# A change to a kernel

A Trainium2 kernel in Tile. Each change is traced through the code before it is run; then its result is given, and at the end why.

## The inputs

From the reference program:

~~~python
D_MODEL = 1024
BATCH = 1
SEQ = 256
DEPTH = 2
GRID_W = 64
CTX_LEN = 256
D_CONV = D_MODEL // 4
CONV_K = 3
D_GMLP = D_MODEL // 4
GMLP_GROUPS = 4
GMLP_CHUNK = 128
HEAD_DIM = 64
N_HEADS = D_MODEL // 128
N_KV_HEADS = N_HEADS // 4
Q_PER_KV = N_HEADS // N_KV_HEADS
WINDOW = 128
ATT_BLOCK = 128
ROPE_BASE = 10000.0
N_BRANCH = 3
D_FF_DENSE = ((8 * D_MODEL // 3) + 255) // 256 * 256
N_EXPERTS = 8
TOP_K = 2
D_FF_EXPERT = 7 * D_MODEL // 2
N_DENSE = (DEPTH + 1) // 2
N_MOE = DEPTH // 2
EPS = 1e-6
NEG_INF = -1e30
OFF_CONV = 0
OFF_GMLP = OFF_CONV + 3 * D_CONV
OFF_Q = OFF_GMLP + 2 * D_GMLP
OFF_K = OFF_Q + N_HEADS * HEAD_DIM
OFF_V = OFF_K + N_KV_HEADS * HEAD_DIM
OFF_GATE = OFF_V + N_KV_HEADS * HEAD_DIM
D_IN = OFF_GATE + N_BRANCH * D_MODEL
KV_W = N_KV_HEADS * HEAD_DIM
kernel_name = "hybrid_parallel_conv_gmlp_swa_moe_dit"
_drawn_inputs = setup_inputs
def setup_inputs(seed: int = 0) -> dict:
    key = jax.random.key(seed)
    ks = jax.random.split(key, 24)
    f32 = jnp.float32
    def nrm(k, shape, scale):
        return jax.random.normal(k, shape, f32) * scale
    D = D_MODEL
    return {
        "x": nrm(ks[0], (BATCH, SEQ, D), 1.0),
        "c": nrm(ks[1], (BATCH, D), 1.0),
        "ctx": nrm(ks[2], (BATCH, CTX_LEN, D), 1.0),
        "c_ctx": nrm(ks[3], (D,), 1.0),
        "w_mod": nrm(ks[4], (DEPTH, D, 6 * D), 0.5 * D ** -0.5),
        "b_mod": nrm(ks[5], (DEPTH, 6 * D), 0.01),
        "norm1_g": 1.0 + nrm(ks[6], (DEPTH, D), 0.05),
        "norm2_g": 1.0 + nrm(ks[7], (DEPTH, D), 0.05),
        "w_in": nrm(ks[8], (DEPTH, D, D_IN), D ** -0.5),
        "conv_w": nrm(ks[9], (DEPTH, CONV_K, D_CONV), CONV_K ** -0.5),
        "gmlp_ws": nrm(ks[10], (DEPTH, GMLP_GROUPS, GMLP_CHUNK, GMLP_CHUNK), GMLP_CHUNK ** -0.5),
        "gmlp_b": 1.0 + nrm(ks[11], (DEPTH, GMLP_GROUPS, GMLP_CHUNK), 0.05),
        "attn_sink": nrm(ks[12], (DEPTH, N_HEADS), 0.5),
        "w_br_conv": nrm(ks[13], (DEPTH, D_CONV, D), D_CONV ** -0.5),
        "w_br_gmlp": nrm(ks[14], (DEPTH, D_GMLP, D), D_GMLP ** -0.5),
        "w_br_attn": nrm(ks[15], (DEPTH, N_HEADS * HEAD_DIM, D), (N_HEADS * HEAD_DIM) ** -0.5),
        "w_out": nrm(ks[16], (DEPTH, D, D), D ** -0.5),
        "ffn_w_gu": nrm(ks[17], (N_DENSE, D, 2 * D_FF_DENSE), D ** -0.5),
        "ffn_w_d": nrm(ks[18], (N_DENSE, D_FF_DENSE, D), D_FF_DENSE ** -0.5),
        "moe_router": nrm(ks[19], (N_MOE, D, N_EXPERTS), D ** -0.5),
        "moe_w_gu": nrm(ks[20], (N_MOE, N_EXPERTS, D, 2 * D_FF_EXPERT), D ** -0.5),
        "moe_w_d": nrm(ks[21], (N_MOE, N_EXPERTS, D_FF_EXPERT, D), D_FF_EXPERT ** -0.5),
        "final_norm_g": 1.0 + nrm(ks[22], (D,), 0.05),
    }
def setup_inputs(seed=0):
    import zlib
    import numpy as np
    out = dict(_drawn_inputs(seed))
    spreads = {}
    factors = {'ctx': 11.53, 'gmlp_b': 4.459, 'attn_sink': 50.546}
    for name, (base, spread) in spreads.items():
        noise = np.random.default_rng([zlib.crc32(name.encode()), seed]).standard_normal(out[name].shape)
        drawn = base * np.exp(spread * noise) if base else spread * noise
        out[name] = __import__('jax').numpy.asarray(drawn.astype(out[name].dtype))
    for name, factor in factors.items():
        out[name] = (out[name] * factor).astype(out[name].dtype)
    return out
~~~

## The kernel

This version passes the check below. Parts that the changes do not touch are left out, as marked.

~~~python
import math
from contextlib import ExitStack
import numpy as np
import concourse.bass as bass
import concourse.tile as tile
from concourse import mybir
from concourse._compat import with_exitstack
F32 = mybir.dt.float32
F32R = mybir.dt.float32r
BF16 = mybir.dt.bfloat16
I32 = mybir.dt.int32
U32 = mybir.dt.uint32
AF = mybir.ActivationFunctionType
OP = mybir.AluOpType
D = 1024
KD = 8
NT = 512
NX = 256
# ... lines 19 to 22 left out
NE = 8
FE = 3584
NS = FE // 512
SLOTS = 192
# ... lines 27 to 42 left out
class Chunk:
    def __init__(self, ap, cols, pool=16):
        self.ap, self.cols, self.pool = ap, cols, pool
        self.raw = self.hi = self.lo = None
class Stream:
    def __init__(self, nc, chunks):
        self.nc, self.chunks = nc, chunks
# ... lines 50 to 52 left out
        self.held = []
# ... lines 54 to 58 left out
    def dma(self):
        while self.n_dma < len(self.chunks) and self.raw_slots:
            c = self.chunks[self.n_dma]
# ... lines 62 to 65 left out
    def conv_high(self):
        c = self.ready = self.chunks[self.n_conv]
        pool, th, _ = self.pair_slots[0]
        c.hi = pool.tile([128, 2048], F32R, name=th)
        self.nc.scalar.copy(c.hi[:, :c.cols], c.raw[:, :c.cols])
    def conv(self, upto):
        while self.n_conv < min(upto, len(self.chunks)) and self.pair_slots:
            c = self.chunks[self.n_conv]
            pool, th, tl = c.pair = self.pair_slots.pop(0)
            n = c.cols
            if self.ready is not c:
                c.hi = pool.tile([128, 2048], F32R, name=th)
            c.lo = pool.tile([128, 2048], F32R, name=tl)
            if self.ready is c:
                self.ready = None
            else:
                self.nc.scalar.copy(c.hi[:, :n], c.raw[:, :n])
            m = n * (16 - c.pool) // 16
            for eng, a, b in ((self.nc.vector, 0, m), (self.nc.gpsimd, m, n)):
                if a < b:
                    eng.tensor_tensor(c.lo[:, a:b], c.raw[:, a:b], c.hi[:, a:b].bitcast(F32), op=OP.subtract)
            self.raw_slots.append(c.slot)
            self.n_conv += 1
            self.dma()
    def take(self, n=1):
        self.pair_slots += [c.pair for c in self.held]
        self.conv(self.n_take + n)
        got = self.chunks[self.n_take:self.n_take + n]
        self.held = list(got)
# ... lines 95 to 97 left out
    def free(self, c):
        self.held.remove(c)
        self.pair_slots.append(c.pair)
        self.conv(self.n_take + self.lead)
@with_exitstack
def backbone_kernel(ctx, tc, xT, small, const, moe_const, gmw, gmb, modk, modd, wa, wg2, wg4, wo, fgu, fd, mgu, mdn, fing, out):
    nc = tc.nc
    ctx.enter_context(tc.manual_schedule())
    glob = ctx.enter_context(tc.tile_pool(name="glob", bufs=1))
    layer_stack = ExitStack()
    body = layer_stack.enter_context(tc.tile_pool(name="body", bufs=1, side="right"))
    ps = layer_stack.enter_context(tc.tile_pool(name="ps", bufs=1, space=bass.MemoryType.PSUM))
    def psum(tag):
        bufs = {"mm": 3, "sc": 2, "tp": 2, "pv": 1}[tag]
        return ps.tile([128, 512], F32, name=tag, bufs=bufs)
    mm = nc.tensor.matmul
# ... lines 114 to 128 left out
    sv = {n: sml[:, a:b] for n, (a, b) in SM.items()}
    def mixer_chunks(l):
        p = 8 if l else 16
        res = [Chunk(wa[l, j], 2048, 0 if l == 0 and j == 1 else p) for j in range(5)]
        res += [Chunk(wa[l, 5], 2048, p)]
        res += [Chunk(wg2[l, 8 + j], 1280, p) for j in range(8)]
        res += [Chunk(wa[l, j], 2048, p) for j in range(6, 8)]
        res += [Chunk(wg2[l, j], 1280, p) for j in range(8)]
        res += [Chunk(wg4[l, j], 1536, p) for j in range(8)]
        return res + [Chunk(wo[l, j], 2048, 0) for j in range(4)]
    chunks = mixer_chunks(0)
    for hf in range(2):
# ... lines 141 to 151 stand in the diff
        if not mod_rows:
            mod_rows.append(rawp.tile([128, 2048], F32, name="mraw").rearrange("p (t k) -> p t k", t=2))
        while loads[0] < min(upto, 2 * len(mod_order)):
            l, j = mod_order[loads[0] // 2]
            t = loads[0] % 2
            nc.sync.dma_start(mod_rows[0][:, t], modd[l * 24 + j][:, t * 1024:(t + 1) * 1024])
            loads[0] += 1
    def columns(w, l, i, vs, bias=0.0):
        for v in vs:
            for h in range(2):
                o = (modv if h else mcol)[:, l, v, i:i + 1]
                nc.vector.tensor_tensor_reduce(scr(), w[:, h * 512:(h + 1) * 512], crows[:, v, h * 512:(h + 1) * 512],
                                               scale=1.0, scalar=mcol[:, l, v, i:i + 1] if h else bias,
                                               op0=OP.mult, op1=OP.add, accum_out=o)
    def mod_piece(n, t, v, last):
# ... lines 167 to 169 left out
        loads[1] += last
    mod_order = [(0, j) for j in range(8, 24)] + [(1, j) for j in range(24)]
    background = []
    for n, (l, j) in enumerate(mod_order):
        nv = 2 if l == 0 or j < 8 else 1
        background += [lambda n=n, t=t, v=v, last=v == nv - 1: mod_piece(n, t, v, last) for t in range(2) for v in range(nv)]
    done = [0]
    def bg(n):
        for _ in range(min(n, len(background))):
# ... lines 179 to 197 left out
    st = Stream(nc, chunks)
    rawp = ctx.enter_context(tc.tile_pool(name="rawp", bufs=1))
# ... lines 200 to 202 left out
    front = front_stack.enter_context(tc.tile_pool(name="front", bufs=1, side="right"))
    crow_stack = ExitStack()
    crows = crow_stack.enter_context(tc.tile_pool(name="crows", bufs=1, side="right")).tile([128, 2, D], F32, name="crows")
    def scr(dt=F32):
        return front.tile([128, 512], dt, name="scr", bufs=10)
    def tiny(n=8, dt=F32):
        return glob.tile([128, n], dt, name="tiny", bufs=24)
    def rsqrt(nv, n):
        y, t = tiny(), tiny()
        nc.vector.tensor_scalar(y[:, :n].bitcast(I32), nv.bitcast(I32), -0.5, MAGIC, op0=OP.mult, op1=OP.add)
        for _ in range(3):
# ... lines 214 to 221 left out
    mkp = mk_stack.enter_context(tc.tile_pool(name="mkp", bufs=1))
    mkt = []
    def load_mk(j):
        mkt.append(mkp.tile([128, 2048], F32, name="mk", bufs=5))
        nc.sync.dma_start(mkt[j], modk[j])
    def square(k, n, pool=KD - 2):
        s = scr()
        dst = sq_acc[:, :n] if k == 0 else s[:, :n]
        nc.scalar.activation(dst, x[:, k, :n], AF.Square)
# ... lines 231 to 233 left out
    def silu(dst, src, t):
        nc.scalar.activation(t, src, AF.Tanh, scale=0.5)
        nc.vector.scalar_tensor_tensor(t, t, 1.0, src, op0=OP.add, op1=OP.mult)
        nc.vector.tensor_scalar(dst, t, 0.5, None, op0=OP.mult)
# ... lines 238 to 249 left out
    for g in range(4):
        p = psum("mm" if g < 3 else "sc")
        for i in range(4):
            v, kk = divmod(4 * g + i, KD)
            mm(p[:, i * 128:(i + 1) * 128], cTv[:, kk, v:v + 1].to_broadcast([128, 128]), ident, start=True, stop=True)
        cp.append(p)
# ... lines 256 to 259 left out
    for g in range(4):
        nc.scalar.copy(crows.rearrange("p v k -> p (v k)")[:, g * 512:(g + 1) * 512], cp[g])
    def inv_rms(nt, then=None):
        ss = psum("pv")
        for i in range(nt):
            mm(ss[:, i:i + 1], sq_acc[:, i * 128:(i + 1) * 128], ones[:, 0:1], start=True, stop=True)
# ... lines 266 to 344 left out
    def prod(p, wh, wl, ah, al, ks, n, first=True, last=True):
# ... lines 346 to 352 left out
    def block2(c, nn, acts=None, ks=range(KD), p=None):
# ... lines 354 to 356 left out
        for k in ks:
            for i in range(2):
                prod(p[i], lambda k: h[:, k, i * 128:i * 128 + 128], lambda k: g[:, k, i * 128:i * 128 + 128], ah, al, [k], nn,
                     first=k == 0, last=k == KD - 1)
        return p
    def mixer(l, kv, extra=()):
# ... lines 363 to 367 left out
        mp = mix_stack.enter_context(tc.tile_pool(name=f"mix{l}", bufs=1))
        mix = mp.tile([128, KD, n], F32, name="mix")
        q = {}
        yh, yl = {}, {}
# ... lines 372 to 384 left out
        def block(c, col, width, nn, acts=None):
# ... lines 386 to 401 left out
        for j in range(2):
            c = st.take()
            for i in range(2):
# ... lines 405 to 408 left out
                if j == 0 and i == 0:
# ... lines 410 to 416 left out
                    pt = psum("tp")
# ... lines 418 to 424 left out
        def att_q(j):
# ... lines 426 to 429 left out
            src = q[t][:, s * NX:(s + 1) * NX]
# ... lines 431 to 449 left out
        def att_b(j):
# ... lines 451 to 453 left out
            mx, nm, den, es = tiny(), tiny(), tiny(), tiny()
            if s == 0:
                p = [scr(), scr()]
                for i in range(2):
                    nc.vector.tensor_tensor_reduce(p[i], u["s"][i], mask[:, i, :], scale=0.125, scalar=-1e30, op0=OP.add, op1=OP.max,
                                                   accum_out=mx[:, i:i + 1])
# ... lines 460 to 463 left out
            else:
# ... lines 465 to 469 left out
                for i in range(2):
                    nc.scalar.activation(p[:, i * NX:(i + 1) * NX], sc[:, i, :], AF.Exp, bias=nm[:, i:i + 1], scale=0.125,
                                         accum_out=den[:, i:i + 1])
# ... lines 473 to 479 left out
        def att_c(j):
# ... lines 481 to 484 left out
            for g in range(nk // 2):
                pt = psum("tp")
# ... lines 487 to 496 left out
        def att_d(j):
# ... lines 498 to 503 left out
            if t not in yh:
                yh[t] = mp.tile([128, n], F32R, name="q", bufs=5)
                yl[t] = mp.tile([128, n], F32R, name="yl", bufs=4)
# ... lines 507 to 527 left out
        for g in range(ns):
            pg = psum("mm")
            for i in range(2):
                o = pg[:, i * NX:(i + 1) * NX]
                ts = slice((2 * g + i) * 128, (2 * g + i + 1) * 128)
# ... lines 533 to 560 left out
        for i in range(2):
            p = block(c, i * 128, 128, n)
            cc.append(mp.tile([128, n], F32, name="cc", bufs=2))
# ... lines 564 to 582 left out
        def gate_pass(kb, ah, al, first, ticks):
            for d in range(KD):
# ... lines 585 to 590 left out
                tg = scr()
# ... lines 592 to 643 left out
        for j in range(4):
# ... lines 645 to 647 left out
            for i in range(2):
                p = pp[i] if pp else block(c, i * 128, 128, n, acts)
                d = 2 * j + i
                for s in range(ns):
                    xs = x[:, d, s * NX:(s + 1) * NX]
                    nc.vector.scalar_tensor_tensor(xs, p[:, s * NX:(s + 1) * NX], mcolumn(l, s, 2, d), xs, op0=OP.mult, op1=OP.add)
# ... lines 654 to 657 left out
    def gelu2(p, n):
        s, t = scr(), scr()
        nc.scalar.activation(s[:, :n], p[:, :n], AF.Square)
# ... lines 661 to 679 left out
    fp = ffn_stack.enter_context(tc.tile_pool(name="ffn", bufs=1))
    for hf in range(2):
        ah, al = {}, {}
        for f in range(11):
# ... lines 684 to 687 left out
            if hf == 0 and f == 0:
                for k in range(KD):
                    for i, p in enumerate((pg, pu)):
                        prod(p, lambda k: h[:, k, i * 128:i * 128 + 128], lambda k: g[:, k, i * 128:i * 128 + 128], fh, fl, [k], NT,
                             first=k == 0, last=k == KD - 1)
            else:
                for i, p in enumerate((pg, pu)):
# ... lines 695 to 701 left out
            ah[f] = fp.tile([128, NT], F32R, name="ah", bufs=12)
            al[f] = fp.tile([128, NT], F32R, name="al", bufs=12)
            nc.scalar.copy(ah[f], t)
            nc.vector.tensor_tensor(al[f], t, ah[f].bitcast(F32), op=OP.subtract)
# ... lines 706 to 710 left out
        for d in range(8):
# ... lines 712 to 715 left out
            for s in range(2):
                xs = x[:, d, s * NX:(s + 1) * NX]
                nc.vector.scalar_tensor_tensor(xs, p[:, s * NX:(s + 1) * NX], mcolumn(0, s, 5, d), xs, op0=OP.mult, op1=OP.add)
# ... lines 719 to 725 left out
    pre = ctx.enter_context(tc.tile_pool(name="pre", bufs=1))
    mst = pre.tile([128, 256], F32, name="mst")
    nc.sync.dma_start(mst, moe_const)
    ltri, slots = mst[:, 0:128], mst[:, 128:256]
# ... lines 730 to 743 left out
    norm(1, NT, 0, 1, after=step)
# ... lines 745 to 747 left out
    nc.vector.tensor_tensor(rts, rt, modv[:, 1, 0, 32:40, None].to_broadcast([128, KD, 8]), op=OP.mult)
    rows = []
    def spread(i, g):
        p = psum("mm")
        for k in range(4):
            mm(p[:, k * 128:(k + 1) * 128], mcolumn(1, 0, i, 4 * g + k).to_broadcast([128, 128]), ident, start=True, stop=True)
        o = len(rows)
        rows.append(x[:, 2 * o:2 * o + 2, NX:])
        nc.scalar.copy(rows[o], p.rearrange("p (a b) -> p a b", a=2))
    def router_shift():
        p = psum("mm")
        for k in range(KD):
            mm(p[:, 0:8], mcolumn(1, 0, 3, k).to_broadcast([128, 128]), rt[:, k, :], start=k == 0, stop=k == KD - 1)
        nc.scalar.copy(rtc, p[:, 0:8])
# ... lines 762 to 770 stand in the diff
    rank = mo.tile([128, 2, 8], F32, name="rank")
    rank_h = mo.tile([128, 2, 8], F32, name="rank_h")
    cnt = mo.tile([128, 25], I32, name="cnt")
    none = mo.tile([128, 8], BF16, name="none")
    before, every = [scr(BF16)[:, 0:128] for _ in range(2)]
    nc.gpsimd.memset(none, 0.0)
    nc.gpsimd.memset(every, 1.0)
    nc.gpsimd.tensor_copy(before, ltri)
    pl = [psum("sc"), psum("sc")]
    def router(k):
# ... lines 781 to 784 left out
    ss = psum("pv")
    for i in range(2):
        mm(ss[:, i:i + 1], sq_acc[:, i * 128:(i + 1) * 128], ones[:, 0:1], start=True, stop=True)
    for k in range(3, KD):
        router(k)
    v = tiny()
    nc.vector.tensor_scalar(v[:, :2], ss[:, :2], -0.5 / D, -0.5 * EPS, op0=OP.mult, op1=OP.add)
    r = rsqrt(v[:, :2], 2)
    tms = {}
    quarters = [(0, 0), (1, 0), (0, 1), (1, 1)]
    def token_turn(n):
        i, g = quarters[n]
        p = tms[i, g] = psum("mm" if n < 3 else "tp")
        for k in range(4):
            nc.tensor.transpose(p[:, k * 128:(k + 1) * 128], x[:, 4 * g + k, i * 128:(i + 1) * 128], ident)
# ... lines 800 to 814 stand in the diff
    v8, fi, fh, oh, w = [mo.tile([128, 2, 8], F32, name=nm) for nm in ("v8", "fi", "fh", "oh", "wt")]
    for i in range(2):
        nc.vector.scalar_tensor_tensor(lg[:, i, :], pl[i][:, 0:8], r[:, i:i + 1], rtc, op0=OP.mult, op1=OP.add)
    for i in range(2):
        nc.vector.max(v8[:, i, :], lg[:, i, :])
    for i in range(2):
        nc.vector.max_index(i8[:, i, :], v8[:, i, :], lg[:, i, :])
    nc.vector.tensor_copy(fi[:, :, 0:2], i8[:, :, 0:2])
    where = slots[:, None, 0:8].to_broadcast([128, 2, 8])
    first, second = (fi[:, :, n:n + 1].to_broadcast([128, 2, 8]) for n in range(2))
    nc.vector.tensor_tensor(fh, where, first, op=OP.is_equal)
    nc.vector.tensor_tensor(oh, where, second, op=OP.is_equal)
# ... lines 827 to 837 left out
    nc.vector.tensor_scalar(rank, sel, -4096.0, 4096.0, op0=OP.mult, op1=OP.add)
    count, full = tiny(), tiny()
    nc.vector.tensor_tensor(rank, rank, prk[:, 0:16].rearrange("p (i e) -> p i e", i=2), op=OP.add)
    nc.vector.tensor_copy(count, prk[:, 16:24])
    nc.vector.tensor_scalar(full, prk[:, 16:24], 64.0, None, op0=OP.is_gt)
    nc.vector.scalar_tensor_tensor(rank_h, full[:, None, :].to_broadcast([128, 2, 8]), -128.0, rank, op0=OP.mult, op1=OP.add)
    token_scale(2)
    token_scale(3)
    g2r = mo.tile([128, D], F32, name="g2r")
    for g in range(2):
        p = psum("sc")
        for k in range(4):
            mm(p[:, k * 128:(k + 1) * 128], mcolumn(1, 0, 5, 4 * g + k).to_broadcast([128, 128]), ident, start=True, stop=True)
        nc.scalar.copy(g2r[:, g * 512:(g + 1) * 512], p)
    front_stack.close()
    layer_stack.close()
    mp = ctx.enter_context(tc.tile_pool(name="moe2", bufs=1, side="right", reuse_waits="tile"))
    pm = ctx.enter_context(tc.tile_pool(name="pm", bufs=1, space=bass.MemoryType.PSUM, reuse_waits="tile"))
    st.add_pairs(mp, ("w3",))
    st.lead = 4
    PG, PU, PO, PT = [pm.tile([128, 512], F32, name=nm) for nm in ("PG", "PU", "PO", "PT")]
    PY, PYO = [pm.tile([128, 2, 512], F32, name=nm) for nm in ("PY", "PYO")]
    X = {}
    post, items, pieces = [], [], []
    def run_post():
        while post:
            post.pop(0)()
    def item(bank):
        f = items.pop(0) if items else None
        if f is not None:
            f(bank)
# ... lines 869 to 923 stand in the diff
                    nc.vector.scalar_tensor_tensor(ts[b], p[:, b, :], gs[:, j:j + 1], g2r[:, bs], op0=OP.mult, op1=OP.mult)
                    nc.scalar.copy(yh[:, bs], ts[b])
# ... lines 926 to 941 stand in the diff
                go(False, 0, "Y", True)
            with c2.Else():
# ... lines 944 to 950 stand in the diff
    def modes(e, full, both, half, bank=None):
        with tc.If(full_[e] > 0) as c:
            full()
            if both is not None:
                with tc.If(half_[e] > 0) as c2:
                    both()
                if bank is not None:
                    with c2.Else():
                        idle(bank)
        with c.Else():
            half()
# ... lines 962 to 970 stand in the diff
    nc.vector.tensor_tensor(half, half, full, op=OP.subtract)
    nc.vector.tensor_copy(cnt[:, 8:16], full)
    nc.vector.tensor_scalar(half, half, 1.0, None, op0=OP.add)
    nc.vector.tensor_reduce(most[:, 0:1], count, axis=mybir.AxisListType.X, op=OP.max)
    nc.vector.tensor_copy(cnt[:, 16:24], half)
    nc.vector.tensor_copy(cnt[:, 24:25], most[:, 0:1])
    for d in range(KD):
        prep_x(0, d, (PU, PT, PO, PYO[:, 0])[d % 4])
        run_post()
    nc.vector.tensor_tensor(w[:, :, 0:1], v8[:, :, 1:2], v8[:, :, 0:1], op=OP.subtract)
    nc.scalar.activation(w[:, :, 1:2], w[:, :, 0:1], AF.Exp)
    nc.vector.tensor_scalar(w[:, :, 2:3], w[:, :, 1:2], 1.0, None, op0=OP.add)
    nc.vector.reciprocal(w[:, :, 3:4], w[:, :, 2:3])
    nc.vector.tensor_tensor(w[:, :, 4:5], w[:, :, 1:2], w[:, :, 3:4], op=OP.mult)
    nc.vector.tensor_tensor(gates, fh, w[:, :, 3:4].to_broadcast([128, 2, 8]), op=OP.mult)
    nc.vector.tensor_tensor(oh, oh, w[:, :, 4:5].to_broadcast([128, 2, 8]), op=OP.mult)
    nc.vector.tensor_tensor(gates, gates, oh, op=OP.add)
    def turn(src):
        for k in range(4):
            nc.tensor.transpose(PT[:, k * 128:(k + 1) * 128], src[:, k * 128:(k + 1) * 128], ident)
    def turn_o(src, bank):
        for k in range(4):
            nc.tensor.transpose(bank[:, k * 64:(k + 1) * 64], src[0:64, k * 128:(k + 1) * 128], ident[0:64, 0:64])
    def turned(e):
        hh, hl, hs = [mp.tile([128, 4, 128], F32R, name=nm) for nm in ("hh", "hl", "hs")]
        def full():
            nc.scalar.copy(hh.rearrange("p a b -> p (a b)"), PT)
            nc.vector.tensor_tensor(hl.rearrange("p a b -> p (a b)"), PT, hh.rearrange("p a b -> p (a b)").bitcast(F32), op=OP.subtract)
        def half(bank, to):
            p = bank[:, 0:256].rearrange("p (a b) -> p a b", a=4)
            nc.scalar.copy(to[:, :, 0:64], p)
            nc.vector.tensor_tensor(to[:, :, 64:128], p, to[:, :, 0:64].bitcast(F32), op=OP.subtract)
        modes(e, full, None, lambda: half(PT, hh))
        return hh, hl, hs, half
    def two_chunks(e, go, go_o, dst, dst_o, bank, more=None, then=None):
        cs = st.take(2)
        run_post()
        piece()
        for j in range(2):
            def both():
                go_o(j, cs[j], dst_o)
                if j == 0 and more is not None:
                    more()
            modes(e, lambda: go(j, cs[j], dst), both, lambda: go_o(j, cs[j], dst, True), dst_o)
            if j == 0:
                if then is not None:
                    then()
                st.free(cs[0])
                run_post()
        item(bank)
    def expert_products(e, p, more=None, then=None):
        xe = X[e]["x"]
        def views(c):
            return [a.rearrange("p (k c) -> p k c", k=4) for a in (c.hi, c.lo)]
        def go(j, c, p):
            h, l = views(c)
            for k in range(4):
                kk = 4 * j + k
                xh, xl = xe[:, kk, 0:128], xe[:, kk, 256:384]
                mm(p, xh, h[:, k, :], start=kk == 0, stop=False)
                mm(p, xl, h[:, k, :], start=False, stop=False)
                mm(p, xh, l[:, k, :], start=False, stop=kk == 7)
        def go_o(j, c, p, alone=False):
            for k in range(4):
                kk = 4 * j + k
                for n, w in enumerate(views(c)):
                    mm(p, xe[:, kk, 128:256], w[:, k, :], start=kk == 0 and n == 0, stop=kk == 7 and n == 1)
# ... lines 1038 to 1043 stand in the diff
            h, l = views(c)
# ... lines 1045 to 1060 stand in the diff
        nc.vector.tensor_tensor(dst[0:64], dst[0:64], p[0:64], op=OP.add)
# ... lines 1062 to 1088 stand in the diff
            post.append(lambda: got.setdefault("h", turned(d)))
# ... lines 1090 to 1096 stand in the diff
            expert_products(e, PG)
            tg, to, uo = moe_scr("tg", 1), moe_scr("to"), moe_scr("uo", 1)
            def full():
                nc.scalar.activation(tg, PG, AF.Tanh, scale=0.5)
                nc.vector.scalar_tensor_tensor(tg, tg, 1.0, PG, op0=OP.add, op1=OP.mult)
            modes(e, full, lambda: whole(uo, PO), lambda: whole(uo, PG))
            def gate():
                with tc.If(half_[e] > 0):
                    nc.scalar.activation(to[0:64], uo[0:64], AF.Tanh, scale=0.5)
# ... lines 1106 to 1112 stand in the diff
            modes(e, lambda: nc.vector.tensor_tensor(tg, tg, PU, op=OP.mult), lambda: last(PO), lambda: last(PU))
        else:
            run_post()
            rest()
        if n > 0:
# ... lines 1118 to 1145 stand in the diff
            nc.sync.dma_start(w, src)
            return w.rearrange("p (a c) -> p a c", c=512)
        for s in range(NS):
            for g, p in enumerate((PG, PU)):
                for j in range(2):
                    w = load(mgu[e, s, 2 * g + j])
                    for k in range(4):
                        mm(p[0:64, :], xs[:, 4 * j + k, :], w[:, k, :], start=j == 0 and k == 0, stop=j == 1 and k == 3)
            tg = moe_scr("tg", 1)
            nc.scalar.activation(tg[0:64], PG[0:64], AF.Tanh, scale=0.5)
            nc.vector.scalar_tensor_tensor(tg[0:64], tg[0:64], 1.0, PG[0:64], op0=OP.add, op1=OP.mult)
            nc.vector.tensor_tensor(tg[0:64], tg[0:64], PU[0:64], op=OP.mult)
            for k in range(4):
                nc.tensor.transpose(PT[:, k * 64:(k + 1) * 64], tg[0:64, k * 128:(k + 1) * 128], ident[0:64, 0:64])
            h = mp.tile([128, 4, 64], F32, name="hs")
            nc.vector.tensor_copy(h.rearrange("p a b -> p (a b)"), PT[:, 0:256])
            for j in range(2):
                w = load(mdn[e, s, j])
                for f in range(2):
                    for b in range(2):
                        mm(PY[0:64, b, :], h[:, 2 * j + f, :], w[:, 2 * f + b, :], start=s == 0 and j == 0 and f == 0, stop=s == NS - 1 and j == 1 and f == 1)
        y = [moe_scr(nm, 1) for nm in ("tg", "uo")]
        for g in range(2):
            nc.vector.tensor_scalar(y[g][0:64], PY[0:64, g, :], gs[0:64, 0:1], None, op0=OP.mult)
        for i in range(2):
            for g in range(2):
                mm(PO, pt[0:64, i * 128:(i + 1) * 128], y[g][0:64], start=True, stop=True)
                r = xt[:, i, g * 512:(g + 1) * 512]
                t = moe_scr("to")
                nc.vector.tensor_tensor(t, g2r[:, g * 512:(g + 1) * 512], PO, op=OP.mult)
                nc.vector.tensor_tensor(r, r, t, op=OP.add)
    with tc.If(most_ > SLOTS):
        for e in range(NE):
            with tc.If(load_count(e, 4) > SLOTS):
# ... lines 1180 to 1191 stand in the diff
    r = rsqrt(v[:, 0:2], 2)
# ... lines 1193 to 1199 stand in the diff
            else:
                nc.vector.scalar_tensor_tensor(o, xt[:, i, cs], r[:, i:i + 1], finr[:, cs], op0=OP.mult, op1=OP.mult)
            nc.sync.dma_start(out[i * 128:(i + 1) * 128, cs], o)
def shape_constants():
    f = np.float32
    ident = np.eye(128, dtype=f)
    rot = np.zeros((128, 128), f)
    for b in range(0, 128, 32):
        for i in range(16):
            rot[b + 16 + i, b + i] = -1.0
            rot[b + i, b + 16 + i] = 1.0
# ... lines 1211 to 1215 left out
    cos = np.cos(ang).astype(f).T
    sin = np.sin(ang).astype(f).T
# ... lines 1218 to 1225 left out
def layouts(i):
# ... lines 1227 to 1230 left out
    def cols(v):
        return v.reshape(-1, 128).T
    d = {}
    X = np.concatenate([i["x"][0], i["ctx"][0]], axis=0)
    d["xT"] = A(X.T.reshape(8, 128, 512).transpose(1, 0, 2).reshape(128, 4096))
# ... lines 1236 to 1254 left out
    for l in range(2):
# ... lines 1256 to 1258 left out
        wa.append(kmaj(a, 256))
# ... lines 1260 to 1262 left out
        wg2.append(np.concatenate([np.concatenate([g[0:8], bc], axis=2), np.concatenate([g[8:16], bg], axis=2)], axis=0))
        wg4.append(np.concatenate([g[16:24], ba], axis=2))
# ... lines 1265 to 1270 left out
    d["mgu"] = A(mg.reshape(8, 7, 4, 128, 2048))
    md = i["moe_w_d"][0].reshape(8, 7, 2, 2, 128, 1024).transpose(0, 1, 2, 4, 3, 5)
    d["mdn"] = A(md.reshape(8, 7, 2, 128, 2048))
    d["fing"] = A(i["final_norm_g"].reshape(1, 1024))
    return d
_INS = ["xT", "small", "const", "moe_const", "gmw", "gmb", "modk", "modd", "wa", "wg2", "wg4", "wo", "fgu", "fd", "mgu", "mdn", "fing"]
def kernel(**inputs):
    import concourse.bacc as bacc
    from concourse.bass_utils import run_bass_kernel_spmd
    lay = layouts({k: np.asarray(v) for k, v in inputs.items()})
    nc = bacc.Bacc("TRN2", target_bir_lowering=False, num_devices=1)
    arrays, args = {}, []
    for name in _INS:
        a = lay[name]
        arrays[f"in_{name}_dram"] = a
        args.append(nc.dram_tensor(f"in_{name}_dram", a.shape, mybir.dt.from_np(a.dtype), kind="ExternalInput").ap())
    args.append(nc.dram_tensor("out_0_dram", (NX, D), F32, kind="ExternalOutput").ap())
# ... lines 1288 to 1290 left out
    return r.results[0]["out_0_dram"].reshape(1, NX, D)
~~~

## The check

Each version is built for the chip and then run in the instruction-level simulator with its race detector on. The run must end, and the outputs must be finite and agree with the reference within bounds. A version can fail by a data race, a semaphore race, a deadlock, NaN or inf, wrong values, a read of memory that it has not written, or a refusal by the build. The simulator fills memory that was never written with NaN and refuses most reads of bytes that still belong to an earlier tile. Tile gives a tile its slot at its first write; tiles of one tag take their slots in the order in which the code first writes them, while other ready work may be reordered; a deadlock over slots is found when the kernel is built.

## Change 1, to the kernel above

~~~diff
--- before.py
+++ after.py
@@ -141,11 +141,14 @@
         chunks += [Chunk(fgu[hf * 11 + f], 2048, 16 if hf or f else 0) for f in range(11)]
         chunks += [Chunk(fd[hf, d], 1408) for d in range(8)]
     chunks += mixer_chunks(1)
+    steps = sorted((NS * e + 2 * s, e, s) for e in range(NE) for s in range(NS))
     for n in range(NE * NS + 1):
         if n < NE * NS:
-            chunks += [Chunk(mgu[n // NS, n % NS, j], 2048, 5) for j in range(4)]
+            _, e, s = steps[n]
+            chunks += [Chunk(mgu[e, s, j], 2048, 5) for j in range(4)]
         if n > 0:
-            chunks += [Chunk(mdn[(n - 1) // NS, (n - 1) % NS, j], 2048, 5 if n < NE * NS or j else 16) for j in range(2)]
+            _, e, s = steps[n - 1]
+            chunks += [Chunk(mdn[e, s, j], 2048, 5 if n < NE * NS or j else 16) for j in range(2)]
     mod_rows = []
     loads = [0, 0]
     def mod_load(upto):
@@ -762,9 +765,7 @@
     mixer(1, kv, [lambda i=i, g=g: spread(i, g) for i in (3, 4) for g in range(2)] + [router_shift])
     mo = ctx.enter_context(tc.tile_pool(name="moe", bufs=1))
     xt = mo.tile([128, 2, D], F32, name="xt")
-    acc = mo.tile([128, 2, D], F32, name="acc")
-    tmh = mo.tile([128, 2, D], F32R, name="tmh")
-    tml = mo.tile([128, 2, D], F32R, name="tml")
+    tm = mo.tile([128, 2, D], F32, name="tm")
     lg = mo.tile([128, 2, 8], F32, name="lg")
     sel = mo.tile([128, 2, 8], BF16, name="sel")
     gates = mo.tile([128, 2, 8], F32, name="gates")
@@ -800,15 +801,10 @@
         nc.scalar.copy(xt[:, i, g * 512:(g + 1) * 512], p)
     def token_scale(n):
         i, g = quarters[n]
-        t, p = acc[:, i, g * 512:(g + 1) * 512], tms[i, g]
-        tms[i, g] = t
+        t, p = tm[:, i, g * 512:(g + 1) * 512], tms[i, g]
         tv, pv_ = (a.rearrange("p (a b) -> p a b", a=2) for a in (t, p))
         nc.vector.scalar_tensor_tensor(tv, pv_, r[:, i:i + 1], rows[2 + g], op0=OP.mult, op1=OP.mult)
         nc.gpsimd.tensor_tensor(tv, tv, rows[g], op=OP.add)
-        nc.scalar.copy(tmh[:, i, g * 512:(g + 1) * 512], t)
-    def token_low(i, g):
-        o = slice(g * 512, (g + 1) * 512)
-        nc.vector.tensor_tensor(tml[:, i, o], tms[i, g], tmh[:, i, o].bitcast(F32), op=OP.subtract)
     token_turn(0)
     token_turn(1)
     i8 = mo.tile([128, 2, 8], U32, name="i8")
@@ -869,55 +865,64 @@
     def piece():
         if pieces:
             pieces.pop(0)()
+    TOGETHER = NS - 3
     def prep_p(e, bank=None):
-        P = mp.tile([128, 2, 384], F32R, name="P")
+        P = mp.tile([128, 2, NX], F32, name="P")
         for i in range(2):
-            wide = P[:, i, :].rearrange("p (a b) -> p a b", b=128)[:, 0:3:2, :]
-            nc.vector.tensor_scalar(wide, slots[:, None, :].to_broadcast([128, 2, 128]), rank[:, i, e:e + 1], None, op0=OP.is_equal)
+            nc.vector.tensor_scalar(P[:, i, 0:128], slots, rank[:, i, e:e + 1], None, op0=OP.is_equal)
             side = P[:, i, 128:256].rearrange("p (a b) -> p a b", a=2)
             nc.vector.tensor_scalar(side, slots[:, None, 0:64].to_broadcast([128, 2, 64]), rank_h[:, i, e:e + 1], None, op0=OP.is_equal)
-        X[e] = dict(P=P, x=mp.tile([128, KD, 2 * SLOTS], F32R, name="Xe", bufs=2))
+        X[e] = dict(P=P, x=mp.tile([128, KD, 2 * SLOTS], F32R, name="Xe", bufs=3))
     def prep_x(e, d, bank):
         P = X[e]["P"]
-        for h, tm in enumerate((tmh, tml)):
-            for i in range(2):
-                mm(bank[:, h * NX:(h + 1) * NX], tm[:, i, d * 128:(d + 1) * 128], P[:, i, h * 128:h * 128 + NX], start=i == 0, stop=i == 1)
-        o = X[e]["x"][:, d].rearrange("p (h t) -> p h t", h=2)
-        b = bass.AP(tensor=bank.tensor, offset=bank.offset, ap=[list(bank.ap[0]), [320, 2], [1, SLOTS]])
-        if d % 2:
-            post.append(lambda: nc.scalar.copy(o, b))
-        else:
-            post.append(lambda: nc.vector.tensor_copy(o, b))
+        for i in range(2):
+            mm(bank[:, 0:SLOTS], tm[:, i, d * 128:(d + 1) * 128], P[:, i, 0:SLOTS], start=i == 0, stop=i == 1)
+        xe = X[e]["x"][:, d]
+        def split():
+            nc.scalar.copy(xe[:, 0:SLOTS], bank[:, 0:SLOTS])
+            for o, a, b in ((256, 0, 128), (192, 128, 192)):
+                nc.vector.tensor_tensor(xe[:, o:o + b - a], bank[:, a:b], xe[:, a:b].bitcast(F32), op=OP.subtract)
+        post.append(split)
     def prep_g(e, bank):
-        P = X[e]["P"].bitcast(F32)
+        P = X[e]["P"]
         for s in range(2):
             for i in range(2):
                 mm(bank[:, s:s + 1], P[:, i, s * 128:(s + 1) * 128], gates[:, i, e:e + 1], start=i == 0, stop=i == 1)
-        X[e]["g"] = gs = mp.tile([128, 2], F32, name="gs", bufs=2)
+        X[e]["g"] = gs = mp.tile([128, 2], F32, name="gs", bufs=3)
         post.append(lambda: nc.vector.tensor_copy(gs, bank[:, 0:2]))
     def prep_t(e, bank):
-        P = X[e]["P"].bitcast(F32)
+        P = X[e]["P"]
         for s in range(2):
             for i in range(2):
                 nc.tensor.transpose(bank[:, s * NX + i * 128:s * NX + (i + 1) * 128], P[:, i, s * 128:(s + 1) * 128], ident)
-        X[e]["T"] = pt = mp.tile([128, 2, NX], F32R, name="Pt", bufs=2)
+        X[e]["T"] = pt = mp.tile([128, 2, NX], F32, name="Pt", bufs=3)
         post.append(lambda: nc.scalar.copy(pt.rearrange("p a b -> p (a b)"), bank))
+    def tiles(e):
+        return (("Y", PY, 0, full_[e]), ("YO", PYO, 1, half_[e]))
+    def drain(e, s):
+        for nm, p, j, cond in tiles(e):
+            if s == 0:
+                X[e][nm] = mp.tile([128, D], F32, name=nm, bufs=2)
+            y, g = X[e][nm], X[e]["g"][:, j:j + 1]
+            with tc.If(cond > 0):
+                for b in range(2):
+                    o = y[:, b * 512:(b + 1) * 512]
+                    if s == 0:
+                        nc.vector.tensor_scalar(o, p[:, b, :], g, None, op0=OP.mult)
+                    else:
+                        nc.vector.scalar_tensor_tensor(o, p[:, b, :], g, o, op0=OP.mult, op1=OP.add)
     def scale_y(e):
-        def go(nm, p, gs, cond):
-            X[e][nm] = yh, yl = [mp.tile([128, D], F32R, name=nm + h) for h in "hl"]
-            src = p.rearrange("p a b -> p (a b)")
+        for nm, _, _, cond in tiles(e):
+            y = X[e][nm]
             with tc.If(cond > 0):
-                nc.scalar.mul(yh, src, gs)
-                nc.vector.scalar_tensor_tensor(yl, src, gs, yh.bitcast(F32), op0=OP.mult, op1=OP.subtract)
-        gs = X[e]["g"]
-        go("Y", PY, gs[:, 0:1], full_[e])
-        go("YO", PYO, gs[:, 1:2], half_[e])
+                nc.vector.tensor_tensor(y, y, g2r, op=OP.mult)
     def scale_last():
         e = NE - 1
         gs = X[e]["g"]
         ts = [moe_scr("to"), moe_scr("to")]
-        for nm, p, j, cond in (("Y", PY, 0, full_[e]), ("YO", PYO, 1, half_[e])):
-            X[e][nm] = yh, yl = [mp.tile([128, D], F32R, name=nm + h) for h in "hl"]
+        for nm, p, j, cond in tiles(e):
+            both = mp.tile([128, KD, 2 * SLOTS], F32R, name="Xe", bufs=3).rearrange("p a b -> p (a b)")
+            X[e][nm] = yh, yl = both[:, 0:D], both[:, D:2 * D]
             with tc.If(cond > 0):
                 for b in range(2):
                     bs = slice(b * 512, (b + 1) * 512)
@@ -926,16 +931,13 @@
                 for b in range(2):
                     bs = slice(b * 512, (b + 1) * 512)
                     nc.vector.tensor_tensor(yl[:, bs], ts[b], yh[:, bs].bitcast(F32), op=OP.subtract)
-    def residual(i, g):
-        a, r = (v[:, i, g * 512:(g + 1) * 512] for v in (acc, xt))
-        nc.gpsimd.tensor_tensor(a, a, g2r[:, g * 512:(g + 1) * 512], op=OP.mult)
-        nc.vector.tensor_tensor(r, r, a, op=OP.add)
-    def scatter(e, i, g, bank, dst=None):
-        pt = X[e]["T"]
+    def scatter(e, i, g, bank, pt=None):
+        pt = pt or X[e]["T"]
         ts, gs = slice(i * 128, (i + 1) * 128), slice(g * 512, (g + 1) * 512)
         def go(first, s, nm, last):
-            for n, y in enumerate(X[e][nm]):
-                mm(bank, pt[:, s, ts], y[:, gs], start=first and n == 0, stop=last and n == 1)
+            ys = X[e][nm] if isinstance(X[e][nm], tuple) else (X[e][nm],)
+            for n, y in enumerate(ys):
+                mm(bank, pt[:, s, ts], y[:, gs], start=first and n == 0, stop=last and n == len(ys) - 1)
         with tc.If(full_[e] > 0) as c:
             with tc.If(half_[e] > 0) as c2:
                 go(True, 1, "YO", False)
@@ -944,7 +946,7 @@
                 go(True, 0, "Y", True)
         with c.Else():
             go(True, 1, "YO", True)
-        a = (acc if dst is None else dst)[:, i, gs]
+        a = xt[:, i, gs]
         post.append(lambda: nc.vector.tensor_tensor(a, a, bank, op=OP.add))
     def idle(bank):
         mm(bank[0:8, 0:8], none, none, start=True, stop=True)
@@ -962,9 +964,6 @@
     def moe_scr(nm, bufs=2):
         return mp.tile([128, 512], F32, name=nm, bufs=bufs)
     prep_p(0)
-    for i, g in quarters:
-        token_low(i, g)
-    nc.gpsimd.memset(acc, 0.0)
     half, most = tiny(), tiny()
     nc.vector.tensor_scalar(half, count, 128.0, None, op0=OP.is_gt)
     nc.vector.tensor_copy(cnt[:, 0:8], count)
@@ -1038,6 +1037,8 @@
         two_chunks(e, go, go_o, p, PO, PT, more, then)
     def down(e, s, h3):
         hh, hl, hs, _ = h3
+        first = e < NE - 1 or s <= TOGETHER
+        last = e < NE - 1 or s < TOGETHER or s == NS - 1
         def views(c):
             return [a.rearrange("p (f b c) -> p f b c", f=2, b=2) for a in (c.hi, c.lo)]
         def go(j, c, p):
@@ -1045,16 +1046,16 @@
             for f in range(2):
                 ff = 2 * j + f
                 for b in range(2):
-                    mm(p[:, b, :], hh[:, ff, :], h[:, f, b, :], start=s == 0 and ff == 0, stop=False)
+                    mm(p[:, b, :], hh[:, ff, :], h[:, f, b, :], start=first and ff == 0, stop=False)
                     mm(p[:, b, :], hh[:, ff, :], l[:, f, b, :], start=False, stop=False)
-                    mm(p[:, b, :], hl[:, ff, :], h[:, f, b, :], start=False, stop=s == NS - 1 and ff == 3)
+                    mm(p[:, b, :], hl[:, ff, :], h[:, f, b, :], start=False, stop=last and ff == 3)
         def go_o(j, c, p, alone=False):
             src = hh if alone else hs
             for f in range(2):
                 ff = 2 * j + f
                 for n, w in enumerate(views(c)):
                     for b in range(2):
-                        mm(PYO[:, b, :], src[:, ff, :], w[:, f, b, :], start=s == 0 and ff == 0 and n == 0, stop=s == NS - 1 and ff == 3 and n == 1)
+                        mm(PYO[:, b, :], src[:, ff, :], w[:, f, b, :], start=first and ff == 0 and n == 0, stop=last and ff == 3 and n == 1)
         two_chunks(e, go, go_o, PY, PYO[:, 0], PU)
     def whole(dst, p):
         nc.scalar.copy(dst[0:64], p[64:128])
@@ -1062,27 +1063,27 @@
     engines = [mybir.EngineType.PE, mybir.EngineType.DVE, mybir.EngineType.Activation, mybir.EngineType.SP]
     def load_count(e, n):
         return nc.values_load(cnt[0:1, e:e + 1], engines=engines[:n], min_val=0, max_val=NX, skip_runtime_bounds_check_because="only compared")
+    def scatters(e):
+        return [None] * 2 + [lambda bank, i=i, g=g: scatter(e, i, g, bank) for i in range(2) for g in range(2)]
     full_, half_ = [], []
     most_ = load_count(24, 4)
     t = None
     for n in range(NE * NS + 1):
-        e, s = divmod(n, NS)
-        d, ds = divmod(n - 1, NS)
+        _, e, s = steps[n] if n < NE * NS else (0, NE, 0)
+        _, d, ds = steps[n - 1]
         if s == 0 and e < NE:
             full_.append(load_count(8 + e, 3))
             half_.append(load_count(16 + e, 3))
-            items += [None] * 4
-            if e > 0:
-                items += [lambda bank, e=e, i=i, g=g: scatter(e - 1, i, g, bank) for i in range(2) for g in range(2)]
-            else:
-                items += [lambda bank: prep_g(0, bank), lambda bank: prep_t(0, bank), None, None]
-            if e + 1 == NE:
-                items += [None] * 3 + [lambda bank, i=i, g=g: residual(i, g) for i in range(2) for g in range(2)]
-            else:
-                items += [None, lambda bank, e=e: prep_p(e + 1)]
+            if e == 0:
+                items += [lambda bank: prep_g(0, bank), lambda bank: prep_t(0, bank)]
+            elif e > 1:
+                items += scatters(e - 2) + [None] * 2
+            if e + 1 < NE:
+                items += [lambda bank, e=e: prep_p(e + 1)]
                 items += [lambda bank, e=e, k=k: prep_x(e + 1, k, bank) for k in range(KD)]
                 items += [lambda bank, e=e: prep_g(e + 1, bank), lambda bank, e=e: prep_t(e + 1, bank)]
-                items += [None]
+        if e == NE - 1 and s == TOGETHER:
+            items += scatters(e - 1) + scatters(e)[2:]
         got = {}
         if n > 0:
             modes(d, lambda: turn(t[0]), None, lambda: turn_o(t[1], PT))
@@ -1090,7 +1091,7 @@
         def more():
             turn_o(t[1], PG)
         def rest():
-            if s == 0 or e == NE:
+            if d != e:
                 modes(d, lambda: None, more, lambda: idle(PT), PT)
             modes(d, lambda: None, lambda: got["h"][3](PG, got["h"][2]), lambda: None)
         if e < NE:
@@ -1106,7 +1107,7 @@
                     nc.vector.scalar_tensor_tensor(to[0:64], to[0:64], 1.0, uo[0:64], op0=OP.add, op1=OP.mult)
             post.append(gate)
         if e < NE:
-            expert_products(e, PU, more if s else None, rest if n else None)
+            expert_products(e, PU, more if d == e else None, rest if n else None)
             def last(u):
                 whole(uo, u)
                 nc.vector.tensor_tensor(to[0:64], to[0:64], uo[0:64], op=OP.mult)
@@ -1118,28 +1119,32 @@
             if n == NE * NS - 1:
                 st.lead = 1
             down(d, ds, got["h"])
-            if ds == NS - 1 and e < NE:
+            if d < NE - 1 or ds < TOGETHER:
+                pieces.append(lambda d=d, ds=ds: drain(d, ds))
+            if ds == (NS if d < NE - 1 else TOGETHER) - 1:
                 pieces.append(lambda d=d: scale_y(d))
         t = (tg, to)
     finr = rawp.tile([128, 2048], F32, name="raw1")[:, :D]
     nc.sync.dma_start(finr, bass.AP(tensor=fing.tensor, offset=fing.offset, ap=[[0, 128], [1, D]]))
+    ptr = mp.tile([128, 2, NX], F32R, name="Pt", bufs=3)
+    nc.scalar.copy(ptr, X[NE - 1]["T"])
     scale_last()
     def spill(e):
         P = mp.tile([128, 2, 64], F32, name="P")
         for i in range(2):
             nc.vector.tensor_scalar(P[:, i, :], slots[:, 0:64], float(SLOTS), rank[:, i, e:e + 1], op0=OP.add, op1=OP.is_equal)
-        xs = mp.tile([128, KD, 64], F32, name="Xe", bufs=2)
+        room = mp.tile([128, KD, 2 * SLOTS], F32, name="Xe", bufs=3)
+        xs, pt = room[:, :, 0:64], room[:, 0, 64:64 + NX]
         for d in range(KD):
-            for n, (tm, i) in enumerate((tm, i) for tm in (tmh, tml) for i in range(2)):
-                mm(PO[:, 0:64], tm[:, i, d * 128:(d + 1) * 128].bitcast(F32), P[:, i, :], start=n == 0, stop=n == 3)
+            for i in range(2):
+                mm(PO[:, 0:64], tm[:, i, d * 128:(d + 1) * 128], P[:, i, :], start=i == 0, stop=i == 1)
             nc.vector.tensor_copy(xs[:, d, :], PO[:, 0:64])
         for i in range(2):
             mm(PO[0:64, 0:1], P[:, i, :], gates[:, i, e:e + 1], start=i == 0, stop=i == 1)
-        gs = mp.tile([128, 2], F32, name="gs", bufs=2)
+        gs = mp.tile([128, 2], F32, name="gs", bufs=3)
         nc.vector.tensor_copy(gs[0:64, 0:1], PO[0:64, 0:1])
         for i in range(2):
             nc.tensor.transpose(PT[0:64, i * 128:(i + 1) * 128], P[:, i, :], ident)
-        pt = mp.tile([128, NX], F32, name="Xe", bufs=2)
         nc.vector.tensor_copy(pt[0:64, :], PT[0:64, :NX])
         def load(src):
             w = rawp.tile([128, 2048], F32, name="raw0")
@@ -1180,12 +1185,12 @@
                 spill(e)
     for g in range(2):
         for i in range(2):
-            scatter(NE - 1, i, g, (PU, PT, PG, PO)[2 * i + g], xt)
+            scatter(NE - 1, i, g, (PU, PT, PG, PO)[2 * i + g], ptr)
         run_post()
     ss = tiny()
     for g in range(2):
         for i in range(2):
-            nc.scalar.activation(acc[:, i, g * 512:(g + 1) * 512], xt[:, i, g * 512:(g + 1) * 512], AF.Square, accum_out=ss[:, 2 * g + i:2 * g + i + 1])
+            nc.scalar.activation(tm[:, i, g * 512:(g + 1) * 512], xt[:, i, g * 512:(g + 1) * 512], AF.Square, accum_out=ss[:, 2 * g + i:2 * g + i + 1])
     v = tiny()
     nc.vector.tensor_tensor(v[:, 0:2], ss[:, 0:2], ss[:, 2:4], op=OP.add)
     nc.vector.tensor_scalar(v[:, 0:2], v[:, 0:2], -0.5 / D, -0.5 * EPS, op0=OP.mult, op1=OP.add)
@@ -1193,7 +1198,7 @@
     for i in range(2):
         for g in range(2):
             cs = slice(g * 512, (g + 1) * 512)
-            o = acc[:, i, cs]
+            o = tm[:, i, cs]
             if i and g:
                 nc.gpsimd.tensor_scalar(o, xt[:, i, cs], r[:, i:i + 1], None, op0=OP.mult)
                 nc.gpsimd.tensor_tensor(o, o, finr[:, cs], op=OP.mult)
~~~

### Trace

1. The hunks, in order.
- H1: weight chunks follow `steps`, sorted by 7e+2s.
- H2, H3: `acc`, `tmh`, `tml`, `token_low` give way to one F32 tile `tm`.
- H4: `P` becomes F32 [128,2,256]; `Xe`, `gs`, `Pt` get bufs=3; `prep_x` uses fp32 matmuls and `split`; new `tiles`, `drain`; tags `Y`, `YO` F32 [128,1024] bufs=2; `scale_last` takes `Xe` tiles.
- H5, H6: `residual` goes; `scatter` adds into `xt` and takes `pt`.
- H7: `token_low` calls and the `acc` memset go.
- H8: `first`/`last` drive the flags on PY and PYO.
- H9 to H12: loop over `steps`, new item lists, `d != e` tests, `drain` and `scale_y` pieces, tile `ptr`.
- H12 to H14: `spill` shares one `Xe` tile; tail uses `tm` and `ptr`.

2. Order of `steps`. Even experts have even keys and odd experts odd keys, except that 7e parity alternates, so neighbours never tie; e and e+2 span 7e..7e+12 and 7e+14.., so they never overlap. Sequence: n0..3 = (0,0..3), n4 (1,0), n5 (0,4), n6 (1,1), n7 (0,5), n8 (1,2), n9 (0,6), n10 (1,3), n11 (2,0), n12 (1,4), n16 (1,6), n18 (3,0). Expert e≥1 starts at n=7e−3. The tail: n46 (7,0), n47 (6,4), n48 (7,1), n50 (7,2), n51 (6,6), n52 (7,3), n53 (7,4), n55 (7,6). The chunk list uses `steps[n]` and `steps[n - 1]` like the loop, four `mgu` then two `mdn`, so weights match. `full_` is appended in increasing e before first use.

3. Item timing. `two_chunks` pops one item and one piece; n0 has two calls, later trips three, except n56 with one, so trip n holds pops 3n−1, 3n, 3n+1 for n from 1 to 55.
- e=0: 13 items, pops 0..12; `prep_x(1,7)` at pop 10 (n3 down), its `split` runs at the `run_post` of n4's first call, before the products of (1,0). `prep_g(1)` pop 11.
- e=1 at n4 (pop 11): two left over, then 11 items, pops 13..23; expert 2 starts at pop 32.
- e=2 at n11 (pop 32): Nones 32, 33; scatters of expert 0 at 34..37; `prep_p(3)` at 40; `prep_x` 41..48; `prep_t` 50; expert 3 starts at pop 53.
Is `Y` of expert 0 scaled before pop 34? `down(0,6)` is in n10; its `drain` and `scale_y` pieces pop in n11 calls 1 and 2 (pops 32, 33). The scatter at 34 follows them. The same 21-pop period holds through e=7.

4. Piece lag. Does a `drain` run before the next `down` restarts PY? After n10 two pieces queue; n11 pops both before its down call. After n51 one piece (6,·) at a time; n52's down is (6,6), giving two pieces popped in n53 calls 1 and 2. n53's down is (7,3): `ds < TOGETHER`, and `ds == 3`, so `drain(7,3)` and `scale_y(7)` pop in n54 calls 1 and 2, before n54's down (7,4) with `first` true. No drain is overtaken.

5. Tail items at n53 (pop 158): Nones 158, 159; scatters of 6 at 160..163, after `scale_y(6)` at call 2 of n53; scatters of 7 at 164, 165, 166 (n55) and 167, the single call of n56. The list ends exactly there. `scale_last` rebinds `X[7]["Y"]` only after the loop; the last posted add runs at the first `run_post` of the tail, which follows `scatter(7,0,0,PU)` in program order.

6. That last point is a suspicion. Pop 167 is `item(PU)` in `down`: `scatter(7,1,1,PU)` writes PU and posts `xt[:,1,512:] += PU`. After the loop come `finr`, `ptr`, `scale_last`, the `spill` branch, then `scatter(NE - 1, 0, 0, PU, ptr)` for g=0, i=0, with bank index 2·0+0 = 0, which is PU. Then i=1 writes PG, and only then `run_post()`. The printed diff shows no `run_post` between the loop end and this scatter: the lines from `t = (tg, to)` to `def spill` are contiguous, `scale_last` holds none, and lines 1177 to 1186 are all printed. In the passing version the list for e=7 was 4+4+3+4 = 15 items over 21 pops, with `residual` posting nothing, so nothing was pending there.

7. The count of step 5 needs checking, since step 6 rests on it. Steps total 56, trips n0..n56. Index of (7,0): keys below 49 are experts 0..5 minus those ≥49 (expert 5 spans 35..47, all below) = 42, plus expert 6 keys 42, 44, 46, 48 = 46. So n46 = (7,0), key 50 (6,4) n47, 51 n48, 52 n49, 53 n50, 54 (6,6) n51, 55 (7,3) n52, 57 (7,4) n53, 59 n54, 61 n55. `scatters(6)` has 6 entries, `scatters(7)[2:]` has 4, total 10. The list is empty at n53, as e=7 added 8 at n46. Calls: n53 three, n54 three, n55 three, n56 one: 10 pops. The tenth is the down call of n56, bank PU, item `scatter(7, i=1, g=1)`. The count stands.

8. Consequence. The post list at the first tail `run_post` is: `xt[:,1,512:] += PU`, `xt[:,0,:512] += PU`, `xt[:,1,:512] += PG`. Dependencies are traced in program order, so the first add reads PU after the tail matmul with `start=True` has overwritten it. Tokens 128..255, columns 512..1023, lose expert 7's contribution from s=0..3 and gain the s=4..6 contribution meant for tokens 0..127, columns 0..511. All reads are ordered and finite. With `spill` taken PU would be overwritten too, but PU is wrong either way. Roughly a quarter of tokens route to expert 7, so many rows err by the size of a gated expert output.

9. Earlier faults. `pt = pt or X[e]["T"]` evaluates the truth of the tile `ptr`; the Trainium skill does not say how that object behaves. `X[e][nm] = yh, yl = a, b` binds a tuple, so `isinstance(..., tuple)` holds. `split` writes xe 0:192 high, 256:384 low of 0:128, 192:256 low of 128:192; readers use 0:128, 256:384 and 128:256, all written. `Y` with bufs=2: `Y` of expert 0 is last read at pop 37 (n12 down), and `drain(2,0)` is queued after n12's down, so the slot is free first. `Xe` bufs=3 holds at most e, e+1, e+2; in the tail experts 7's tile is finished. `ptr` is copied from a live `Pt` with one other slot free.

10. Space per partition. Removed `acc`, `tmh`, `tml` 24 KiB, added `tm` 8 KiB: −16. `Xe` +12 KiB, `Pt` +2, `P` −1, `Y`/`YO` 16 KiB before and after. Net about −3 KiB, so no growth.

11. Weighing. No slot deadlock or unwritten read follows from the printed lines; a build refusal from `pt or` or the plain fp32 operands stays possible but unshown. The overwrite of PU before its pending add is certain on every schedule, ordered, and finite. The forecast is wrong values.

Verdict before the run: it gives wrong values (chance of passing: 7 in 100).

### Result

The version deadlocked.

~~~text
DeadlockException: Deadlock detected!
Tile Xe_25349 (needed by I-25338, BassTileConditionalBlock from kernel.py::1182) is waiting for a slot of tag 'Xe' (without tag= or offset=, a tile's tag is its name) of pool 'moe2' (bufs=3); only 2 of that tag's slots are held (by Xe_25322, Xe_25330), but this control-flow block can't start until as many are free as its body uses.
If the tiles on a line above must be live at the same time, raise bufs= for their tag or give some of them another tag.
  line 1293, in kernel: with tile.TileContext(nc) as tc:
~~~

## Trying a fix

The message says the conditional at line 1182, `tc.If(most_ > SLOTS)`, waits for `Xe` slots: bufs=3, two held. The holders are likely the two `both` tiles of `scale_last`, live until the tail scatters. The body makes `room` once per expert, eight times, so one free slot is too few. Moving `scale_last` into `Xe` set this off. A repair must need one slot: one `room` shared by all spills, which run in turn.

Two late-post slips are mended too. Step 6 names the add left pending on PU. At n=0, `prep_t(0)` is item two, in PT, and without a `down` its copy stays pending while n=1's `turn` overwrites PT.

~~~diff
--- before.py
+++ after.py
@@ -1087,4 +1087,5 @@
         got = {}
         if n > 0:
+            run_post()
             modes(d, lambda: turn(t[0]), None, lambda: turn_o(t[1], PT))
             post.append(lambda: got.setdefault("h", turned(d)))
@@ -1129,10 +1130,11 @@
     ptr = mp.tile([128, 2, NX], F32R, name="Pt", bufs=3)
     nc.scalar.copy(ptr, X[NE - 1]["T"])
+    run_post()
     scale_last()
+    room = mp.tile([128, KD, 2 * SLOTS], F32, name="Xe", bufs=3)
     def spill(e):
         P = mp.tile([128, 2, 64], F32, name="P")
         for i in range(2):
             nc.vector.tensor_scalar(P[:, i, :], slots[:, 0:64], float(SLOTS), rank[:, i, e:e + 1], op0=OP.add, op1=OP.is_equal)
-        room = mp.tile([128, KD, 2 * SLOTS], F32, name="Xe", bufs=3)
         xs, pt = room[:, :, 0:64], room[:, 0, 64:64 + NX]
         for d in range(KD):
~~~

Two `both` tiles and one `room` make exactly the three slots of `Xe`, and expert 7's own tile has had its last read. No space is added. The two `run_post()` calls put each pending read of PT or PU ahead of its overwrite. The risk is that a tile first written inside a nested conditional and shared by eight of them is handled badly, though `hs` already lives across nested conditionals; a further hidden value fault is possible. Chance of passing: 77 in 100.

The patched version passed the check.

The run confirms that one `room` placed beside the two `both` tiles clears the deadlock; the patched version was not run on a chip. The patch cures the fault. The two `run_post()` hunks follow from the code, but no run tested them alone; in the loop, only n = 1 needs one. "A repair must need one slot" is too strong: the message also offers more `bufs` or another tag, though no run tried either. Nor does "eight times, so one free slot is too few" follow from the count of tiles: the block also makes eight `P` tiles, on one slot. The message shows only that the body asks for more `Xe` slots than the one left free. The spills give up separate tiles.

## Why change 1 failed

The deciding rule comes from the message: a control-flow block cannot start until as many slots are free as its body uses. The holders are read by scatters after the block, so they cannot be released before it. The earlier kernel also took `Xe` tiles in `spill`, two per call with bufs=2, but `scale_last` used tags `nm + h`, so no `Xe` tile lived across the block.

On a chip. The build stops while the instructions are being ordered, so no program exists and nothing reaches a chip.

The trace in hindsight. Step 9 went wrong: "`Xe` bufs=3 holds at most e, e+1, e+2; in the tail experts 7's tile is finished." It counted only the tiles of `prep_p` and assumed the tag was free afterwards. Step 1 had noted that "`scale_last` takes `Xe` tiles" and "`spill` shares one `Xe` tile", yet no step added them up. Step 11's "No slot deadlock ... follows from the printed lines" is therefore false, and a build failure ranks before wrong values.

The counts of steps 2 to 7 and 10 hold on recount, except that the earlier kernel's 15 items in step 6 had 22 pops, not 21, counting the `down` call of the last trip. Step 9 also undercounts `Pt`: only expert 7's tile is live when `ptr` is written, so two slots are free, not one. In step 4, the `down` of n51 is (7,2), so the piece left then is `drain(7, 2)`, not one of expert 6. Step 1 numbers fourteen hunks where the diff has fifteen. None of these slips bears on the result.

The overwrite of PU in steps 6 to 8 follows from the code, but no run showed it, as the build stopped first. Step 3 counted the pops of the first expert without following their banks, and so missed the like overwrite of PT: `prep_t(0)` is pop 1, in the last call of n = 0.

To carry over. When a change gives a pool tag to tiles that live across a `tc.If` block and are not used in it, take the slots they hold off the tag's `bufs` and ask whether the rest is enough for the block's body, since, as the message says, the block can't start until as many are free as its body uses. That number is not simply the count of tiles made in the block: the earlier kernel's block made sixteen `Xe` tiles on two slots, and it built.
